# A change to a kernel

A Trainium2 kernel in Tile. Each change is traced through the code before it is run; then its result is given, and at the end why.

## The inputs

From the reference program:

~~~python
D_MODEL = 1024
BATCH = 1
SEQ = 256
DEPTH = 1
EPS = 1e-6
MLA_HEADS = 8
MLA_NOPE = 64
MLA_ROPE = 32
MLA_V = 64
MLA_QK = MLA_NOPE + MLA_ROPE
MLA_Q_LORA = 384
MLA_KV_LORA = 256
ROPE_THETA = 10000.0
Q_BLOCK = 128
GDN_HEADS = 8
GDN_DK = 64
GDN_DV = 64
CONV_WIDTH = 4
CHUNK = 64
MLA_OUT = MLA_HEADS * MLA_V
GDN_OUT = GDN_HEADS * GDN_DV
D_MIX = MLA_OUT + GDN_OUT
IN_SIZES = (MLA_Q_LORA, MLA_KV_LORA, MLA_ROPE,
            GDN_HEADS * GDN_DK, GDN_HEADS * GDN_DK, GDN_HEADS * GDN_DV,
            GDN_HEADS * GDN_DV, GDN_HEADS, GDN_HEADS)
IN_DIM = sum(IN_SIZES)
CONV_CH = 2 * GDN_HEADS * GDN_DK + GDN_HEADS * GDN_DV
N_EXPERTS = 32
TOP_K = 4
D_EXPERT = D_MODEL
SWIGLU_ALPHA = 1.702
SWIGLU_LIMIT = 7.0
EXPERT_BLOCK = 256
kernel_name = 'hybrid_mla_gdn_moe_adaln_block'
~~~

The reference program's inputs, by name, type and shape:

~~~text
x: float32 [1, 256, 1024]
c: float32 [1, 1024]
positions: int32 [1, 256]
ada_w: float32 [1, 1024, 6144]
ada_b: float32 [1, 6144]
norm1_g: float32 [1, 1024]
w_in: float32 [1, 1024, 2736]
q_norm_g: float32 [1, 384]
w_q_b: float32 [1, 384, 768]
kv_norm_g: float32 [1, 256]
w_kv_b: float32 [1, 256, 1024]
mla_out_g: float32 [1, 512]
conv_w: float32 [1, 4, 1536]
A_log: float32 [1, 8]
dt_bias: float32 [1, 8]
gdn_norm_g: float32 [1, 64]
w_out: float32 [1, 1024, 1024]
norm2_g: float32 [1, 1024]
router_w: float32 [1, 1024, 32]
router_b: float32 [1, 32]
w_gate_up: float32 [1, 32, 1024, 2048]
b_gate_up: float32 [1, 32, 2048]
w_down: float32 [1, 32, 1024, 1024]
b_down: float32 [1, 32, 1024]
final_g: float32 [1024]
~~~

## The kernel

This version passes the check below. Parts that the changes do not touch are left out, as marked.

~~~python
import numpy as np
from contextlib import ExitStack
import concourse.bass as bass
import concourse.tile as tile
from concourse import mybir
from concourse._compat import with_exitstack
F32 = mybir.dt.float32
F32R = mybir.dt.float32r
I32 = mybir.dt.int32
BF16 = mybir.dt.bfloat16
AF = mybir.ActivationFunctionType
OP = mybir.AluOpType
AX = mybir.AxisListType
PSUM = bass.MemoryType.PSUM
# ... lines 15 to 17 left out
NE = 32
CAP = 64
# ... lines 20 to 29 left out
NCONST = _n
# ... lines 31 to 36 left out
    same = (p[:, None] // 64) == (p[None, :] // 64)
# ... lines 38 to 70 left out
def layout(x, c, positions, ada_w, ada_b, norm1_g, w_in, q_norm_g, w_q_b, kv_norm_g, w_kv_b,
# ... lines 72 to 81 left out
    r = {
# ... lines 83 to 86 left out
        "ada_w": a["ada_w"][0],
# ... lines 88 to 100 left out
        "b_down": a["b_down"][0],
# ... lines 102 to 104 left out
class Arena:
    def __init__(self, t, places):
        self.t, self.places, self.holes = t, list(places), []
    def add(self, t, cols):
        self.holes.append((t, 0, cols))
    def alloc(self, n, low=False):
# ... lines 111 to 116 left out
        at = lo if low else hi - n
        self.holes.remove((t, lo, hi))
        for h in ((t, lo, at), (t, at + n, hi)):
            if h[2] > h[1]:
                self.holes.append(h)
        return Buf(t, at, n)
    def free(self, *bufs):
        for b in bufs if not self.places else ():
            t, lo, hi = b.t, b.at, b.at + b.n
            for h in list(self.holes):
# ... lines 127 to 129 left out
                elif h[0] is t and h[1] == hi:
                    hi = h[2]
                    self.holes.remove(h)
            self.holes.append((t, lo, hi))
    def take(self, b):
        t, lo, hi = next(h for h in self.holes if h[0] is b.t and h[1] <= b.at and b.at + b.n <= h[2])
        self.holes.remove((t, lo, hi))
        self.holes += [h for h in ((t, lo, b.at), (t, b.at + b.n, hi)) if h[2] > h[1]]
    def room(self, n):
        return sum((h[2] - h[1]) // n for h in self.holes)
class Buf:
    def __init__(self, t, at, n):
        self.t, self.at, self.n = t, at, n
        self.ap = t[:, at:at + n]
# ... lines 144 to 153 left out
        return self.b[self.i % len(self.b)].ap
    def free(self):
        self.mem.free(*self.b)
ARENA = 34816
PLACES = [3072, 7680, 20480, 15360, 9552, 25088, 6656, 21760, 10240, 0, 26112, 28160, 17056, 31744, 22528, 23040, 32768, 4608, 19456, 5120, 13824, 11264, 512, 25088, 7680, 2560, 16384, 18432, 29440, 20480, 2048, 27136, 7168, 4608, 3584, 14336, 8192, 22528, 26112, 27136, 11264, 3584, 6656, 19456, 5632, 2048, 25088, 26624, 32256, 28160, 512, 10240, 7680, 1024, 11264, 3072, 27136, 4608, 10240, 18432, 4608, 18432, 30720, 9216, 8192, 20480, 21504, 6656, 29696, 27136, 2048, 28160, 7680, 31744, 3072, 29184, 3584, 2048, 25088, 22784, 26368, 22528, 26112, 23040, 23552, 24576, 24064]
# ... lines 159 to 165 stand in the diff
          "B": [(r, 0, CAP // 2) for r in range(18, NE)]}
for _k in "BDBADBAADBAADBABB":
    ITEMS += [_kinds[_k].pop(0) for _ in range(2)]
assert not any(_kinds.values())
UNITS = []
for _n, (_r, _, _) in enumerate(ITEMS):
    if UNITS and ITEMS[UNITS[-1][0]][0] == _r:
        UNITS[-1].append(_n)
    else:
        UNITS.append([_n])
def plan_chunks():
    use = []
# ... lines 178 to 184 left out
def tile_hybrid_layer(ctx: ExitStack, tc: tile.TileContext, A, out: bass.AP):
    nc = tc.nc
    cst = ctx.enter_context(tc.tile_pool(name="cst", bufs=1))
# ... lines 188 to 190 left out
    al, fr = mem.alloc, mem.free
    def bank(i, n=1):
        return ps[:, 512 * i:512 * (i + n)]
    with tc.high_priority(offset=-15):
        class Banks:
            def __init__(self, *ids):
                self.ids, self.i = ids, 0
            def __call__(self, name=None):
                self.i += 1
                return bank(self.ids[(self.i - 1) % len(self.ids)])
        smalls = cst.tile([128, NSMALL], F32, name="smalls")
        used = [0]
    def sm(name, n):
        at = used[0]
        used[0] += n
        assert used[0] <= NSMALL
        return smalls[:, at:at + n]
# ... lines 208 to 216 left out
    def bc(ap, *shape):
        return ap.to_broadcast([ap.shape[0]] + list(shape))
    with tc.high_priority(offset=-247):
        V, S, PE, G = nc.vector, nc.scalar, nc.tensor, nc.gpsimd
# ... lines 221 to 228 left out
    def rstd(dst, src, scale):
        XA(dst, src, AF.Ln, bias=eps_t, scale=scale)
        XA(dst, dst, AF.Exp, scale=-0.5)
    with tc.high_priority(offset=240):
# ... lines 233 to 235 left out
    def mm3(o, a, b, start, stop):
        PE.matmul(o, a[0], b[0], start=start, stop=False, skip_group_check=True)
        PE.matmul(o, a[0], b[1], start=False, stop=False, skip_group_check=True)
        PE.matmul(o, a[1], b[0], start=False, stop=stop, skip_group_check=True)
    def split(hi, lo, src, eng=None):
        last_hi[0] = S.activation(hi, src, AF.Copy)
        (eng or V).tensor_tensor(lo, src, f32(hi), op=OP.subtract)
# ... lines 243 to 246 left out
    K = cst.tile([128, NCONST], F32, name="K")
    nc.scalar.dma_start(K[:, 0:129], A["consts"][:, 0:129])
    early = sm("early", 1137)
# ... lines 250 to 255 left out
    xt = xb.r("p (t d) -> p t d", t=2)
# ... lines 257 to 282 left out
    with tc.high_priority(offset=-35):
        ident = kc("ident")
        lt, leb, bones, tri = kc("lt"), kc("leb"), kc("bones"), kc("tri")
        cmask, le64, iota = kc("cmask"), kc("le64"), kc("iota")
        ones = sm("ones", 128)
# ... lines 288 to 296 left out
        XA(dst, src, AF.Exp, scale=-1.0)
        XA(dst, dst, AF.Ln, bias=1.0)
        XA(dst, dst, AF.Exp, scale=-1.0)
    with tc.high_priority(offset=60):
# ... lines 301 to 303 left out
        ss1, r1, cs = sm("ss1", 2), sm("r1", 2), sm("cs", 8)
        xTb, hTb, rTb = al(2048), al(2048), al(256)
        xT, hT, rT = xTb.r("p (k t) -> p k t", k=8), hTb.r("p (k t) -> p k t", k=8), rTb.ap
    with tc.high_priority(offset=25):
# ... lines 308 to 313 left out
    with tc.high_priority(offset=3):
# ... lines 315 to 319 left out
        V.tensor_scalar(kk, ang, 0.15915494309189535, MAGIC, op0=OP.mult, op1=OP.add)
        V.tensor_scalar(kk, kk, MAGIC, None, op0=OP.subtract)
# ... lines 322 to 415 left out
    with tc.high_priority(offset=-120):
# ... lines 417 to 434 left out
    t2 = Rot(mem, 512, 5)
# ... lines 436 to 438 left out
        S.activation(ac, src, AF.Identity, scale=cwc[:, 3, m:m + 1])
        for s in (1, 2, 3):
            V.scalar_tensor_tensor(ac[:, s:256], src[:, 0:256 - s], cwc[:, 3 - s, m:m + 1], ac[:, s:256], op0=OP.mult, op1=OP.add)
    with tc.high_priority(offset=430):
# ... lines 443 to 465 left out
    for m in range(4):
        sq = t2()
# ... lines 468 to 472 left out
    with tc.high_priority(offset=-60):
# ... lines 474 to 476 left out
    with tc.high_priority(offset=306):
        for dst, lo, sc in ((kk2, 0, -1.0), (kinv, 0, 0.5), (rq, 16, -0.5)):
            XA(dst.rearrange("p t h -> p (t h)"), ln2[:, lo:lo + 16], AF.Exp, scale=sc)
    with tc.high_priority(offset=120):
        V.tensor_scalar(rq, rq, 0.125, None, op0=OP.mult)
        t2.free()
        t2 = Rot(mem, 512, 2)
    with tc.high_priority(offset=4):
# ... lines 485 to 489 left out
        V.tensor_tensor(e2, e2, e1, op=OP.min)
# ... lines 491 to 493 left out
        XA(beta, bv, AF.Exp, scale=-1.0)
        V.tensor_scalar(beta, beta, 1.0, None, op0=OP.add)
        V.reciprocal(beta, beta)
        XA(e2, e2, AF.Ln, bias=1.0)
        V.scalar_tensor_tensor(e2, e1, 0.0, e2, op0=OP.max, op1=OP.add)
# ... lines 499 to 503 left out
        V.tensor_tensor(bhf, bhf, kk2, op=OP.mult)
        gha = gh.rearrange("p t q m -> p (t q m)")
        pg = lb()
        PE.matmul(pg[:, 0:16], leb, gha, start=True, stop=True)
        PE.matmul(pg[:, 16:32], lt, gha, start=True, stop=True)
        pg2 = lb()
    with tc.high_priority(offset=133):
        for c, p in ((0, pg), (1, pg2)):
            PE.matmul(p[:, 32:48], ones[c * 64:(c + 1) * 64, :], gha[c * 64:(c + 1) * 64], start=True, stop=True)
    egf = egs.rearrange("p a t h -> p (a t h)")
    XA(egf[:, 0:48], pg[:, 0:48], AF.Exp)
# ... lines 515 to 523 left out
    def pair():
        b = al(1024)
# ... lines 526 to 532 left out
    with tc.high_priority(offset=25):
        decIb, decI = pair()
        dMb, dM = pair()
    with tc.high_priority(offset=133):
# ... lines 537 to 543 left out
    qkTb, qkT = pair()
    MTb, MT = pair()
    for t in range(2):
# ... lines 547 to 554 left out
        for q in range(2):
            v = pk[q].rearrange("p (m s i) -> p s m i", m=4, s=2)
            cl = slice(q * 256, (q + 1) * 256)
# ... lines 558 to 561 left out
    with tc.high_priority(offset=120):
        fr(decIb, dMb)
    M2 = Banks(6, 7)
    tv = Rot(mem, 512, 1)
    VCb = al(1024)
    VC = VCb.r("p (m t) -> p m t", m=4)
    pv = [bank(4), bank(5)]
# ... lines 569 to 571 left out
                      vw[k // 4][:, (k % 4) * 512 + m * 128:(k % 4) * 512 + m * 128 + 128], hT[:, k], start=k == 0, stop=k == 7)
    with tc.high_priority(offset=-17):
        fr(*vwb)
        zw = load_vz(1, [slots.tile([128, 2048], F32, name=f"zs{i}", tag=f"slot{i}") for i in (2, 3)])
    with tc.high_priority(offset=-10):
# ... lines 577 to 620 stand in the diff
        for t in range(2):
            sq = tm2()
            S.activation(sq[:, 0:384], lat[:, t, 0:384], AF.Square, accum_out=sl[:, t, 0:1])
            sq = tm2()
            S.activation(sq[:, 0:256], lat[:, t, 384:640], AF.Square, accum_out=sl[:, t, 1:2])
    with tc.high_priority(offset=120):
        rstd(sl[:, :, 0], sl[:, :, 0], 1.0 / 384)
        rstd(sl[:, :, 1], sl[:, :, 1], 1.0 / 256)
    for t in range(2):
        S.activation(lat[:, t, 0:384], lat[:, t, 0:384], AF.Identity, scale=sl[:, t, 0:1])
        S.activation(lat[:, t, 384:640], lat[:, t, 384:640], AF.Identity, scale=sl[:, t, 1:2])
    with tc.high_priority(offset=-60):
        lTb = al(1280)
        lT = lTb.r("p (k t) -> p k t", k=5)
    for k in range(5):
        p = M2()
        for t in range(2):
            PE.transpose(p[:, t * 128:(t + 1) * 128], lat[:, t, k * 128:(k + 1) * 128], ident)
        col = qgc[:, k:k + 1] if k < 3 else kgc[:, k - 3:k - 2]
        S.activation(lT[:, k], p[:, 0:256], AF.Identity, scale=col)
    g16 = "p (g i) -> p g i"
    MDb, TTb, TNb = al(512), al(512), al(512)
    PPb = MDb
    T64b, T64 = pair()
    V.memset(T64b.ap, 0.0)
    MT16, T16 = MTb.r(g16, g=16), T64b.r(g16, g=16)
    with tc.high_priority(offset=183):
        for r in range(4):
            rs, cl = slice(32 * r, 32 * r + 32), slice(32 * (r % 2), 32 * (r % 2) + 32)
            for t in range(2):
                hs = slice(8 * t, 8 * t + 8)
                if r % 2:
                    S.activation(MDb.r(g16, g=16)[rs, hs], MT16[rs, hs, cl], AF.Copy)
                else:
                    V.tensor_copy(MDb.r(g16, g=16)[rs, hs], MT16[rs, hs, cl])
    with tc.high_priority(offset=-250):
        XXb, off = al(1024), al(512)
        X0b, X1b = Buf(XXb.t, XXb.at, 512), Buf(XXb.t, XXb.at + 512, 512)
        gi = "p (g h i) -> p i h g"
        V.tensor_tensor(X0b.r(g16, g=16), MDb.r(g16, g=16), kc("neg16")[:, None, :].to_broadcast([128, 16, 32]), op=OP.mult)
        G.tensor_tensor(off.r(g16, g=16), MDb.r(g16, g=16), kc("lev16")[:, None, :].to_broadcast([128, 16, 32]), op=OP.mult)
# ... lines 662 to 666 left out
    with tc.high_priority(offset=247):
        for i in range(1, 16):
            pr = X1b[:, 0:i * i].rearrange("p (c j) -> p c j", c=i)
            V.tensor_tensor(pr, Tn[:, 0:i, 0:i].rearrange("p j c -> p c j"), Mn[:, i, None, 0:i].to_broadcast([128, i, i]), op=OP.mult)
            V.tensor_reduce(Tn[:, i, 0:i], pr, axis=AX.X, op=OP.add)
    x1 = X1b.r("p (i a j) -> p i a j", i=16, a=2)
    with tc.high_priority(offset=120):
        for a in range(2):
            V.tensor_scalar(x1[:, :, a], Tn, kc("half16")[:, a:a + 1], None, op0=OP.mult)
    with tc.high_priority(offset=370):
# ... lines 677 to 679 left out
    def diag(o, a, b, t):
        for h in range(8):
            for r in range(4):
                rs, cl = slice(32 * r, 32 * r + 32), slice(256 * t + 32 * h, 256 * t + 32 * h + 32)
                PE.matmul(o[rs, 32 * h:32 * h + 32], a[rs, cl], b[rs, cl], start=True, stop=True, tile_position=(32 * r, 32 * r))
    for t in range(2):
        cl = slice(256 * t, 256 * t + 256)
        p = Gh[t]()
        diag(p, off, TNb, t)
        S.activation(PPb[:, cl], p[:, 0:256], AF.Copy)
# ... lines 690 to 693 left out
    for t in range(2):
        cl = slice(256 * t, 256 * t + 256)
        p = Gh[t]()
        for h in range(8):
            for c in range(2):
                lo, up = slice(64 * c, 64 * c + 32), slice(64 * c + 32, 64 * c + 64)
                ch = slice(256 * t + 32 * h, 256 * t + 32 * h + 32)
                PE.matmul(p[up, 32 * h:32 * h + 32], MT[t][lo, h * 64 + 32:h * 64 + 64], TNb[lo, ch], start=True, stop=True,
                          tile_position=(64 * c, 64 * c + 32))
        for c in range(2):
            up = slice(64 * c + 32, 64 * c + 64)
            S.activation(PPb[up, cl], p[up, 0:256], AF.Copy)
        p = Gh[t]()
        for h in range(8):
            for c in range(2):
                lo, up = slice(64 * c, 64 * c + 32), slice(64 * c + 32, 64 * c + 64)
                ch = slice(256 * t + 32 * h, 256 * t + 32 * h + 32)
                PE.matmul(p[lo, 32 * h:32 * h + 32], PPb[up, ch], TTb[up, ch], start=True, stop=True,
                          tile_position=(64 * c + 32, 64 * c))
        hs = slice(8 * t, 8 * t + 8)
        for r in range(4):
            rs, c32 = slice(32 * r, 32 * r + 32), slice(32 * (r % 2), 32 * (r % 2) + 32)
            S.activation(T16[rs, hs, c32], TTb.r(g16, g=16)[rs, hs], AF.Copy)
        for c in range(2):
            lo = slice(64 * c, 64 * c + 32)
# ... lines 719 to 726 left out
    Vtb, Vt = pair()
    Ktb, Kt = pair()
    vb = Banks(4, 5)
    with tc.issue_after(inv16.ins):
        for t in range(2):
            p = vb()
            for m in range(4):
                PE.transpose(p[:, m * 128:(m + 1) * 128], VC[:, m, t * 128:(t + 1) * 128], ident)
# ... lines 735 to 739 left out
            for m in range(4):
                PE.transpose(p[:, m * 128:(m + 1) * 128], QN[:, m, 0, t * 128:(t + 1) * 128], ident)
# ... lines 742 to 745 left out
    fr(VCb)
    with tc.high_priority(offset=-345):
        pz2 = [bank(6), bank(7)]
        cH, cL = hH, hL
        zb = al(1024)
# ... lines 751 to 754 left out
    with tc.issue_after(inv16.ins):
        for t in range(2):
            sg = tv()
            sigm(sg, pz2[t])
            V.tensor_mul(z[:, t], pz2[t], sg)
            G.tensor_tensor(z[:, t].rearrange("p (h d) -> p h d", h=8), z[:, t].rearrange("p (h d) -> p h d", h=8),
                            gg[:, None, :].to_broadcast([128, 8, 64]), op=OP.mult)
# ... lines 762 to 768 stand in the diff
        V.tensor_tensor(rw2, rw, G2c[:, :, None].to_broadcast([128, 8, NE]), op=OP.mult)
        p = bank(3)
# ... lines 771 to 776 stand in the diff
        for t in range(2):
            V.tensor_tensor(h8(TE[t]), h8(T64[t]), along(neg_eg[:, t]), op=OP.mult)
    with tc.high_priority(offset=-235):
        ob, og, kS = XXb, [X0b.ap, X1b.ap], off
        vn = [MDb.ap] * 2
        Ss = [TNb[:, 0:256], TNb[:, 256:512]]
        St = None
    for n in range(4):
        t, c = divmod(n, 2)
        r = slice(c * 64, c * 64 + 64)
        if n:
            pks = [bank(0), bank(1)]
# ... lines 789 to 795 left out
            S.activation(kS[r, 256:512], pks[1][r, 0:256], AF.Copy)
# ... lines 797 to 800 left out
        pu = bank(2)
        for i in range(8):
            cl = slice(i * 64, i * 64 + 64)
# ... lines 804 to 806 left out
        V.tensor_tensor(h8(vn[t][r]), h8(pu[r]), along(bhf[r, t]), op=OP.mult)
        if n < 3:
            pkv = bank(0)
            for m in range(4):
                for q in range(2):
                    cl = slice(q * 256 + m * 64, q * 256 + m * 64 + 64)
# ... lines 813 to 821 left out
        for i in range(8):
            cl = slice(i * 64, i * 64 + 64)
# ... lines 824 to 830 left out
    with tc.high_priority(offset=-3):
        fr(QNb, qkTb, T64b, Vtb, Ktb, MTb, MDb, TTb, TNb, off)
    with tc.high_priority(offset=35):
        with tc.issue_after(inv16.ins):
            qhb, khb, vtb = al(2048), al(2048), al(1024)
            qh, kh = qhb.r("p (h t) -> p h t", h=8), khb.r("p (h t) -> p h t", h=8)
            vt = vtb.r("p (t n) -> p t n", t=2)
            def rope(p):
                tm = tm2()
                raw, tm = tm[:, 0:256], tm[:, 256:512]
                S.activation(raw, p[:, 0:256], AF.Copy)
# ... lines 842 to 880 left out
    with tc.high_priority(offset=395):
# ... lines 882 to 888 left out
    with tc.high_priority(offset=120):
        for t in range(2):
            L = 128 * (t + 1)
            for m in range(4):
# ... lines 893 to 901 left out
                for q in range(2):
                    XA(s[:, q], pss[:, q], AF.Exp, bias=mx[:, q:q + 1], scale=SC, accum_out=su[:, q:q + 1])
# ... lines 904 to 906 left out
                p = bank(6)
                for q in range(2):
                    for b in range(t + 1):
                        PE.transpose(p[:, q * L + b * 128:q * L + b * 128 + 128], s[:, q, b * 128:(b + 1) * 128], ident)
                pt = ptr()[:, 0:2 * L]
                S.activation(pt, p[:, 0:2 * L], AF.Copy)
                po = bank(7)[:, m * 128:(m + 1) * 128]
                for q in range(2):
                    h = 2 * m + q
                    for b in range(t + 1):
                        PE.matmul(po[q * 64:(q + 1) * 64], vt[:, b, h * 64:(h + 1) * 64], pt[:, q * L + b * 128:q * L + b * 128 + 128],
                                  start=b == 0, stop=b == t, tile_position=(0, 64 * q))
                V.tensor_copy(oT[:, m, t * 128:(t + 1) * 128], po)
    with tc.high_priority(offset=117):
        pms = bank(4)[:, 0:256]
    for m in range(4):
        sq = tm2()
        S.activation(sq[:, 0:256], oT[:, m], AF.Square)
        PE.matmul(pms, ones, sq[:, 0:256], start=m == 0, stop=m == 3)
    rm = tm2()[:, 0:256]
    rstd(rm, pms, 1.0 / 512)
    with tc.high_priority(offset=-247):
# ... lines 929 to 932 left out
    with tc.high_priority(offset=-183):
        for t in range(2):
            sq = t2()
            V.tensor_mul(sq, og[t], og[t])
            V.tensor_reduce(so[:, t], h8(sq), axis=AX.X, op=OP.add)
# ... lines 938 to 941 left out
            on = t2()
            V.tensor_tensor(h8(on), h8(og[t]), along(so[:, t]), op=OP.mult)
            on2 = t2()
            V.tensor_tensor(on2.rearrange("p (m q d) -> p q m d", m=4, q=2), on.rearrange("p (q m d) -> p q m d", q=2, m=4),
                            z[:, t].rearrange("p (m q d) -> p q m d", m=4, q=2), op=OP.mult)
            p = bank(t)
            for m in range(4):
                PE.transpose(p[:, m * 128:(m + 1) * 128], on2[:, m * 128:(m + 1) * 128], ident)
            pm4 = p.rearrange("p (m t) -> p m t", m=4)
            split(cH[:, 4:8, t * 128:(t + 1) * 128], cL[:, 4:8, t * 128:(t + 1) * 128], pm4)
    pmx = [bank(0), bank(1), bank(2), bank(3)]
    def mix(dc):
        return pmx[dc // 2][:, (dc % 2) * 256:(dc % 2) * 256 + 256]
    wsp = {}
    with tc.high_priority(offset=145):
        for i in range(2, 5):
            FS[i] = slots.tile([128, 2048], F32R, name=f"fw{i}", tag=f"slot{i}")
    def addend(k, dc, start, stop):
        c = slice(dc * 128, dc * 128 + 128)
        mm3(mix(dc), (wsp[k][0][:, c], wsp[k][1][:, c]), (cH[:, k], cL[:, k]), start, stop)
    for n, k in enumerate((4, 5, 6, 7, 0, 1, 2, 3)):
        w = FS[2 + n % 3]
        split(w[:, 0:1024], w[:, 1024:2048], wob[k].ap, G if n < 4 else V)
        wsp[k] = (w[:, 0:1024], w[:, 1024:2048])
        for dc in range(8 if n < 6 else 0):
            addend(k, dc, n == 0 and dc % 2 == 0, False)
# ... lines 968 to 983 stand in the diff
        V.tensor_copy(pqS, pq2[:, 0:256])
        p = bank(6)
    with tc.high_priority(offset=-260):
        for t in range(2):
            PE.matmul(p[:, 64 + t:65 + t], pqS[:, t * 128:(t + 1) * 128], kc("rep4")[:, 0:1], start=True, stop=True)
            routed = PE.matmul(p[:, t * NE:(t + 1) * NE], plS[:, t * 128:(t + 1) * 128], kc("rep4"), start=True, stop=True)
    r2 = sm("r2", 2)
    rstd(r2, p[:, 64:66], 1.0 / D)
    lg, l2, M, W = c3("lg", 2, NE), c3("l2", 2, NE), c3("M", 2, NE), c3("W", 2, NE)
    with tc.high_priority(offset=395):
# ... lines 994 to 1009 stand in the diff
        tv.free()
        tm2.free()
        fr(XXb, zb, qhb, khb, vtb, oTb)
    with tc.high_priority(offset=-25):
        trib, onesb = K[:, 963:1027].bitcast(BF16), early[:, 1024:1088].bitcast(BF16)
        Mb = early[:, 1088:1120].bitcast(BF16).rearrange("p (t e) -> p t e", t=2)
        G.tensor_copy(trib, tri)
        G.tensor_copy(onesb, ones)
# ... lines 1018 to 1021 left out
    with tc.high_priority(offset=127):
        for t in range(2):
            V.match_replace(l2[:, t], v8[:, t], lg[:, t], -BIG)
    def spin(n, after, o=bank(2)):
        for _ in range(n):
            with tc.issue_after(after.ins):
                after = PE.matmul(o, ident, bgu, start=True, stop=True)
    spin(2, routed)
    V.tensor_tensor(Mb, l2, lg, op=OP.not_equal)
    pb = Banks(4, 5, 6, 7)
    pp, pq = pb("ppos"), bank(3)
# ... lines 1033 to 1035 left out
    V.tensor_tensor(M, l2, lg, op=OP.not_equal)
# ... lines 1037 to 1039 left out
    xb = al(2048)
    xt = xb.r("p (t d) -> p t d", t=2)
    for t in range(2):
        for q in range(2):
            p = px()
            for d in range(4):
                PE.transpose(p[:, d * 128:(d + 1) * 128], x2T[:, 4 * q + d, t * 128:(t + 1) * 128], ident)
            S.activation(xt[:, t, q * 512:(q + 1) * 512], p, AF.Copy)
    fr(xTb)
    chunks, chunk = plan_chunks(), {}
    regs = {}
    def expert(r):
        if r < STATIC:
            return slice(r, r + 1)
# ... lines 1054 to 1056 left out
    def pump(static=False):
        free = []
        while len(free) < len(chunks) and mem.room(2048) > 0 and not (static and chunks[len(free)][1] >= STATIC):
            free.append(al(2048, low=True))
        for b in [free[i] for i in LAND] if static else free:
            kind, r, k = chunks.pop(0)
            if kind == "gu":
                nc.sync.dma_start(b.ap, A["w_gate_up"][expert(r), k * 128:(k + 1) * 128, :].rearrange("a p n -> (a p) n"))
            elif r == ITEMS[-1][0]:
                na, c0, n = (4, 0, 512) if k < 2 else (8, 256 * k, 256)
                lo = 4 * k if k < 2 else 0
                for a in range(0, na, 4 if k == 3 else na):
                    m = 4 if k == 3 else na
                    nc.sync.dma_start(b.r("p (a n) -> p a n", a=na)[:, a:a + m],
                                      A["w_down"][expert(r), (lo + a) * 128:(lo + a + m) * 128, c0:c0 + n].rearrange("e (a p) n -> p (e a) n", p=128))
            else:
                nc.sync.dma_start(b.r("p (a n) -> p a n", a=2),
                                  A["w_down"][expert(r), k * 256:(k + 1) * 256, :].rearrange("e (a p) n -> p (e a) n", p=128))
            chunk[kind, r, k] = b
    xgb, yr, mt = Buf(mem.t, 25088, 1024), [Buf(mem.t, 22528, 512).ap, Buf(mem.t, 26112, 512).ap], Buf(mem.t, 23040, 2048)
    mt2 = [mt[:, i * 512:(i + 1) * 512] for i in range(4)]
    mt2b = mt2[0:2] + [early[:, 0:512], early[:, 512:768]]
    ohb = K[:, 707:963]
    pwb, pwt = rw2.rearrange("p k e -> p (k e)"), posi.bitcast(F32)
# ... lines 1081 to 1085 left out
        mem.add(slots.tile([128, 2048], F32, name=f"ws{i}", tag=f"slot{i}"), 2048)
    pump(static=True)
    PW, XT = pwb.rearrange("p (t n) -> p t n", t=2), xgb.r("p (k n) -> p k n", k=8)
    ACT = {}
    oh = ohb.rearrange("p (t n) -> p t n", t=2)
    def hot(eng, o, r, half, w, twice, sc):
        for t in range(2):
            at = (posB if half else pos)[:, t, r:r + 1] if r >= STATIC else pw[:, t, 0, r:r + 1]
            to, num = o[:, t], (iota if r >= STATIC else kc("iota1"))[:, 0:w]
            if twice and w < CAP:
                to, num = to.rearrange("p (c s) -> p c s", c=2), num[:, None, :].to_broadcast([128, 2, w])
            eng.tensor_scalar(to, num, at, sc[:, t], op0=OP.is_equal, op1=OP.mult)
    r2t = r2.rearrange("p (t a) -> p t a", t=2)
    def cols_of(n):
        at = ITEMS[n - 1][2] if n % 2 else 0
        return slice(at, at + ITEMS[n][2])
    def places(b, eng):
        for i, (r, half, w) in enumerate(ITEMS[2 * b:2 * b + 2]):
            if eng is V:
# ... lines 1105 to 1120 stand in the diff
        S.activation(sg, gt, AF.Sigmoid, scale=1.702)
        V.tensor_scalar(up, pgu[1], 7.0, -7.0, op0=OP.min, op1=OP.max)
        V.scalar_tensor_tensor(up, up, 1.0, gt, op0=OP.add, op1=OP.mult)
        V.tensor_mul(up, up, sg)
# ... lines 1125 to 1127 left out
    def gate_up(u, before=lambda k: None, after=lambda k: None):
        e, parts = ITEMS[UNITS[u][0]][0], []
        for n in UNITS[u]:
            m = ITEMS[n][2]
            pgu, nj = [pb("pgate"), pb("pup")] if m == CAP else [pb("pgu")], 128 // m
            parts.append((n, m, pgu, [(pgu[j // nj][j % nj * m:j % nj * m + m, :], j % nj * m) for j in range(4)]))
        for n, m, _, o in parts:
            for j in range(4):
                r = slice(32 * j, 32 * j + 32)
                PE.matmul(o[j][0], bc(permr[r, e:e + 1] if e >= STATIC else ident[r, 32 * j + e:32 * j + e + 1], m), bgu[r],
                          start=True, stop=False, tile_position=(32 * j, o[j][1]))
        for k in range(8):
            before(k)
            w = chunk["gu", e, k]
            for n, m, _, o in parts:
                for j in range(4):
                    PE.matmul(o[j][0], XT[:, k, cols_of(n)], w[:, j * 512:(j + 1) * 512], start=False, stop=k == 7, tile_position=(0, o[j][1]))
            fr(w)
            after(k)
            pump()
        for n, m, pgu, _ in parts:
            ACT[n] = swiglu(pgu, bufs_of(u, n)) if m == CAP else swiglu([pgu[0][0:64], pgu[0][64:128]], bufs_of(u, n), rows=64)
    def transp(u):
        for n in UNITS[u]:
            p, m = pb("pat"), 2 * ITEMS[n][2]
            for k in range(4):
                PE.transpose(p[:, k * m:(k + 1) * m], ACT[n][:, k * 128:(k + 1) * 128], ident[0:m, 0:m])
            at = bufs_of(u, n)[3][:, 0:4 * m]
            S.activation(at, p[:, 0:4 * m], AF.Copy)
            ACT[n] = at
            if n % 2:
                if pending:
                    scatter(pending.pop())
                p = pb("ppw")
                for t in range(2):
                    PE.transpose(p[:, t * 128:(t + 1) * 128], PW[:, t], ident)
                S.activation(pwt, p[:, 0:256], AF.Copy)
    def down(u):
        e, parts = ITEMS[UNITS[u][0]][0], []
        for n in UNITS[u]:
            m = ITEMS[n][2]
            parts.append((n, m, CAP // m, pb("pdn"), ACT[n].rearrange("p (q h s) -> p q h s", q=4, h=2)))
        for k in range(4):
            w = chunk["dn", e, k]
            for n, m, na, p, at in parts:
                for f in (2 * k, 2 * k + 1):
                    h, q = divmod(f, 4)
                    for b in range(2):
                        c = b * 64 + f % na * m
                        PE.matmul(p[c:c + m, :], at[:, q, h], w.r("p (a n) -> p a n", a=2)[:, f % 2, b * 512:(b + 1) * 512],
                                  start=f < na, stop=f >= 8 - na, tile_position=(0, c))
            fr(w)
            pump()
        for n, _, _, p, _ in parts:
# ... lines 1182 to 1192 stand in the diff
        yield
        po = pb("poff")
        for t in range(2):
            PE.matmul(po[0:NE, 0:1], mr[:, t], ones[:, 0:1], start=t == 0, stop=t == 1)
        nbt, nb = sm("nbt", 4), sm("nb", 1)
# ... lines 1198 to 1200 left out
        PE.matmul(po[:, 64:64 + NE], bc(nb[0:NE], 128), tri[0:NE, 0:NE], start=True, stop=True)
        PE.matmul(po[:, 128:128 + NE], bc(nb[0:NE], 128), leb[0:NE, 0:NE], start=True, stop=True)
# ... lines 1203 to 1207 left out
        V.tensor_scalar(mr, slot1, 0.0, None, op0=OP.is_ge)
        V.tensor_scalar(kb, slot1, 64.0, None, op0=OP.is_ge)
# ... lines 1210 to 1212 left out
        V.tensor_scalar(slot1, slot1, 1.0, None, op0=OP.add)
        V.tensor_tensor(ob, kb, bfrom[:, None, :].to_broadcast([128, 2, NE]), op=OP.add)
        V.tensor_scalar(ob, ob, 1.0, None, op0=OP.add)
        V.tensor_tensor(ob, ob, mr, op=OP.mult)
        V.tensor_scalar(ob, ob, 1.0, None, op0=OP.subtract)
        brank, boh, bexp = sm("brank", 1), sm("boh", NE), sm("bexp", 1)
        e = slice(0, NE)
        V.tensor_scalar(boh[e], bto[e], kc("ecol")[e], 0.0, op0=OP.is_le, op1=OP.add, accum_out=brank[e])
        V.tensor_scalar(boh[e], iota[e, 0:NE], brank[e], None, op0=OP.is_equal)
        PE.matmul(po[e, 192:192 + NE], bc(kc("ecol")[e], NE), perm[e], start=True, stop=True)
        V.tensor_tensor(boh[e], boh[e], po[e, 192:192 + NE], op=OP.mult)
        V.tensor_reduce(bexp[e], boh[e], axis=AX.X, op=OP.add)
        yield
        PE.matmul(po[0:1, 256:256 + NE], bexp[e], ident[e, e], start=True, stop=True)
# ... lines 1227 to 1233 left out
    NI = len(ITEMS)
    def ranks():
# ... lines 1236 to 1240 left out
        pi = bank(2)
# ... lines 1242 to 1247 left out
    def weights():
        V.tensor_scalar(nm, v8[:, :, 0], -1.0, None, op0=OP.mult)
        for t in range(2):
            S.activation(W[:, t], lg[:, t], AF.Exp, bias=nm[:, t:t + 1])
# ... lines 1252 to 1255 left out
            PE.matmul(pq[:, 0:NE], onesb, Mb[:, t], start=t == 0, stop=t == 1)
        for t in range(2):
            PE.matmul(pq[0:NE, NE:NE + 1], Mb[:, t], onesb[:, 0:1], start=t == 0, stop=t == 1)
        V.tensor_copy(pw[:, :, 1], W)
    places(0, V)
# ... lines 1261 to 1285 stand in the diff
                        kc("half")[0:2 * NE, :, None].to_broadcast([2 * NE, 2, NE]), op=OP.mult)
        yield
        for t in range(2):
            PE.matmul(pr[:, t * 64:(t + 1) * 64], pwT[0:2 * NE, t * 128:(t + 1) * 128], perm2[0:2 * NE], start=True, stop=True)
        prv = pr[:, 0:128].rearrange("p (t a r) -> p a t r", t=2, a=2)
        V.tensor_scalar(pos, prv[:, 0], 1.0, None, op0=OP.subtract)
        V.tensor_copy(wr, prv[:, 1])
        V.tensor_scalar(posB, pos, -float(CAP), None, op0=OP.add)
        yield
    pwT, perm2, permr = sm("pwT", 256), sm("perm2", 2 * NE), sm("permr", NE)
    pos, wr, posB = c3("pos", 2, NE), c3("wr", 2, NE), c3("posB", 2, NE)
    py = [[bank(2 * t + b) for b in range(2)] for t in range(2)]
# ... lines 1298 to 1304 stand in the diff
            nc.sync.dma_start(fg[1][0:1], A["final_g"])
    fg, over = [], []
# ... lines 1307 to 1319 stand in the diff
                    scatter(pending.pop())
            def behind(k):
                if u == 0 and k == 0:
                    next(ranking)
# ... lines 1324 to 1331 stand in the diff
            if u:
# ... lines 1333 to 1339 stand in the diff
                for b in range(2):
                    p = pb("pfg")
                    PE.matmul(p, ones[0:1], fg[1][0:1, b * 512:(b + 1) * 512], start=True, stop=True)
                    S.activation(fg[0][:, b * 512:(b + 1) * 512], p, AF.Copy)
                for t in range(2):
                    for b in range(2):
                        PE.matmul(py[t][b], ident, xt[:, t, b * 512:(b + 1) * 512], start=False, stop=False, skip_group_check=True)
    bfrom, bto, ob, slot1, bidx, ctr = over
    fgb, gtl = fg[0].ap, fg[1][:, 0:512]
    ots, fin = [al(1024) for _ in range(2)], al(1040)
    ss3, rs = fin[:, 1024:1030].rearrange("p (t k) -> p t k", t=2), fin[:, 1030:1032]
    GROUPS = [(0, 512), (512, 256), (768, 256)]
    for c0, n in GROUPS:
        for b in range(2):
            h, c = divmod(c0 + b * n // 2, 512)
            V.tensor_copy(gtl[b * 64:b * 64 + 64, c0 // 2:c0 // 2 + n // 2], gt2[h * 64:h * 64 + 64, c:c + n // 2])
    def squares(g):
        c0, n = GROUPS[g]
        y = [ps[:, 1024 * t + c0:1024 * t + c0 + n] for t in range(2)]
        S.activation(fin[:, 0:n], y[0], AF.Square, accum_out=ss3[:, 0, g:g + 1])
# ... lines 1360 to 1362 left out
    def gained(g):
        c0, n = GROUPS[g]
        c = slice(c0, c0 + n)
        V.tensor_tensor(ots[0][:, c], ps[:, c], fgb[:, c], op=OP.mult)
        (G if g < 2 else V).tensor_tensor(ots[1][:, c], ots[1][:, c], fgb[:, c], op=OP.mult)
    def store():
        V.tensor_reduce(rs, ss3, axis=AX.X, op=OP.add)
        rstd(rs, rs, 1.0 / D)
        gained(2)
        for t, c0, n in ((1, 0, 512), (0, 0, 512), (0, 512, 512), (1, 512, 256), (1, 768, 256)):
            o = ots[t][:, c0:c0 + n]
            if t and c0 < 768:
                S.activation(o, o, AF.Copy, scale=rs[:, t:t + 1])
# ... lines 1376 to 1379 left out
    at, ml = ACT[NI - 1].rearrange("p (q h s) -> p q h s", q=4, h=2), ITEMS[-1][2]
    na = CAP // ml
    with tc.manual_schedule(engines={mybir.EngineType.Activation}):
        S.activation(ss3[:, 0, 0:1], ACT[NI - 1][:, 0:1], AF.Square)
        S.preload_act_table_set("natural_log_exp_and_others")
        def down4(g):
# ... lines 1386 to 1388 left out
            p, nf = pb("pdn"), 8 // len(wb)
            for f in range(8):
                h, q = divmod(f, 4)
                w = wb[f // nf].r("p (a n) -> p a n", a=nf)[:, f % nf]
                for b in range(2):
                    o = b * 64 + f % na * ml
                    PE.matmul(p[o:o + ml, 0:n], at[:, q, h], w[:, b * n:(b + 1) * n], start=f < na, stop=f >= 8 - na, tile_position=(0, o))
            for b in range(2):
                r = slice(b * 64, b * 64 + 64)
                h, c = divmod(c0 + b * n, 512)
                V.tensor_mul(yr[h][64:128, c:c + n], p[r, 0:n], gtl[r, c0 // 2:c0 // 2 + n])
            fr(*wb)
        down4(0)
        for g in range(3):
# ... lines 1403 to 1406 left out
            for t in range(2):
                PE.matmul(py[t][h][:, c:c + n], pwt[:, t * 128:(t + 1) * 128], yr[h][:, c:c + n], start=False, stop=False, skip_group_check=True)
# ... lines 1409 to 1412 left out
    def overflow():
# ... lines 1414 to 1417 left out
        oh = ohb[:, 0:128].rearrange("p (t s) -> p t s", t=2)
# ... lines 1419 to 1421 left out
        with tc.For_i(0, nblocks, 1) as it:
# ... lines 1423 to 1448 left out
            for a in range(2):
                for h in range(2):
# ... lines 1451 to 1453 left out
                    for k in range(8):
                        PE.matmul(o, xg[:, k], wsl[k][:, j * 512:(j + 1) * 512], start=False, stop=k == 7,
                                  tile_position=(0, h * 64))
# ... lines 1457 to 1460 left out
            at = mt2[3]
            S.activation(at, p, AF.Copy)
            at = at.rearrange("p (q h s) -> p q h s", q=4, h=2)
# ... lines 1464 to 1502 left out
~~~

## The check

Each version is built for the chip and then run in the instruction-level simulator with its race detector on. The run must end, and the outputs must be finite and agree with the reference within bounds. A version can fail by a data race, a semaphore race, a deadlock, NaN or inf, wrong values, a read of memory that it has not written, or a refusal by the build. The simulator fills memory that was never written with NaN and refuses most reads of bytes that still belong to an earlier tile. Tile gives a tile its slot at its first write; tiles of one tag take their slots in the order in which the code first writes them, while other ready work may be reordered; a deadlock over slots is found when the kernel is built.

## Change 1, to the kernel above

~~~diff
--- before.py
+++ after.py
@@ -159,7 +159,6 @@
 NSLOT = 6
 NSMALL = 4062
 STATIC = 2
-GWAYS = [(0, "P"), (1, "A"), (2, "P"), (3, "A")]
 LAND = [11, 13, 12, 19, 0, 6, 9, 10, 7, 14, 15, 18, 8, 17, 16, 5, 3, 1, 2, 4]
 ITEMS = [(r, 0, CAP) for r in range(STATIC)]
 _kinds = {"D": [(r, h, CAP >> h) for r in range(2, 6) for h in range(2)], "A": [(r, 0, CAP) for r in range(6, 18)],
@@ -577,44 +576,32 @@
         gslot = [slots.tile([128, 2048], F32, name=f"gs{i}", tag=f"slot{i}") for i in range(NSLOT - 2, NSLOT)]
         cols = c3("cols", 3, 8)
         gt1c, sh2c, G2c = cols[:, 0], cols[:, 1], cols[:, 2]
-        accs = [al(1024), al(1024)]
-    def gemv(pair):
+        accsb = [al(1024), al(1024)]
+        accs = accsb[0][:, 0:512]
+    def gemv(v0):
+        p = bank(3)
         for k in range(8):
-            for s, (v, way) in enumerate(pair):
-                b, acc = gslot[s][:, k % 2 * 1024:k % 2 * 1024 + 1024], accs[s].ap
-                nc.sync.dma_start(b, A["ada_w"][k * 128:(k + 1) * 128, (2 + v) * 1024:(3 + v) * 1024])
-                if way == "P":
+            b = gslot[k % 2]
+            nc.sync.dma_start(b, A["ada_w"][k * 128:(k + 1) * 128, (2 + v0) * 1024:(4 + v0) * 1024])
+            with tc.high_priority(offset=400):
+                for s in range(2):
                     for j in range(4):
-                        PE.matmul(bank(3)[32 * j:32 * j + 32, 0:256], bc(cs[:, k:k + 1], 32), b[:, 256 * j:256 * j + 256],
-                                  start=k == 0, stop=k == 7, tile_position=(0, 32 * j))
-                elif way == "A":
-                    S.activation(b if k else acc, b, AF.Copy, scale=cs[:, k:k + 1])
-                    if k:
-                        G.tensor_tensor(acc, acc, b, op=OP.add)
-                elif k:
-                    (V if way == "V" else G).scalar_tensor_tensor(acc, b, cs[:, k:k + 1], acc, op0=OP.mult, op1=OP.add)
-                else:
-                    (V if way == "V" else G).tensor_scalar(acc, b, cs[:, k:k + 1], None, op0=OP.mult)
-                if v == 3 and not k:
-                    G.tensor_tensor(acc[0:1], acc[0:1], rowb[0:1], op=OP.add)
-        for s, (v, way) in enumerate(pair):
-            p, acc = bank(3), accs[s]
-            if way == "P":
-                S.activation(acc[:, 0:256], p[:, 0:256], AF.Copy)
-            if v == 3:
-                return s
-            if way == "P":
-                for i in range(2):
-                    PE.transpose(p[:, 256 + i * 128:384 + i * 128], acc[:, i * 128:(i + 1) * 128], ident)
-                o = p[:, 256:512:32].rearrange("p (i j) -> p j i", i=2)
-            else:
-                for m in range(8):
-                    PE.matmul(p[:, m:m + 1], acc[:, m * 128:(m + 1) * 128], ones[:, 0:1], start=True, stop=True)
-                o = p[:, 0:8].rearrange("p (j i) -> p j i", j=4)
+                        c = s * 1024 + 256 * j
+                        PE.matmul(p[32 * j:32 * j + 32, s * 256:s * 256 + 256], bc(cs[:, k:k + 1], 32), b[:, c:c + 256],
+                                  start=not k and not s, stop=k == 7, tile_position=(0, 32 * j), skip_group_check=True)
+        if v0:
+            for j in range(4):
+                PE.matmul(p[32 * j:32 * j + 32, 256:512], ones[0:1, 0:32], rowb[0:1, 256 * j:256 * j + 256],
+                          start=False, stop=True, tile_position=(0, 32 * j), skip_group_check=True)
+        S.activation(accs, p, AF.Copy)
+        for s in range(1 if v0 else 2):
+            v = v0 + s
+            for i in range(2):
+                PE.transpose(p[:, s * 256 + i * 128:s * 256 + i * 128 + 128], accs[:, s * 256 + i * 128:s * 256 + i * 128 + 128], ident)
+            o = p[:, s * 256:s * 256 + 256:32].rearrange("p (i j) -> p j i", i=2)
             V.tensor_tensor(cols[:, v].rearrange("p (j i) -> p j i", j=4), o,
                             abc[:, 16 + 8 * v:24 + 8 * v].rearrange("p (j i) -> p j i", j=4), op=OP.add)
-    with tc.high_priority(offset=28):
-        gemv(GWAYS[0:2])
+    gemv(0)
     sl = c3("sl", 2, 2)
     tm2 = Rot(mem, 512, 2)
     with tc.high_priority(offset=-120):
@@ -762,7 +749,7 @@
     with tc.high_priority(offset=-183):
         rowb = al(1024)
         nc.sync.dma_start(rowb[0:1], A["gt2_b"])
-        gacc = accs[gemv(GWAYS[2:4])]
+        gemv(2)
         fr(rowb)
         V.scalar_tensor_tensor(G2c, G2c, 1.0, n2c, op0=OP.add, op1=OP.mult)
         rw2 = c3("rw2", 8, NE)
@@ -771,6 +758,12 @@
     for k in range(8):
         PE.matmul(p[:, 0:NE], bc(sh2c[:, k:k + 1], 128), rw[:, k], start=k == 0, stop=k == 7)
     V.tensor_tensor(rb, rb, p[:, 0:NE], op=OP.add)
+    gt2 = K[:, 129:641]
+    for j in range(4):
+        r = slice(64 * (j // 2), 64 * (j // 2) + 64)
+        PE.matmul(p[r, j % 2 * 256:j % 2 * 256 + 256], bc(ident[:, 32 * j:32 * j + 1], 64), accs[:, 256:512], start=True, stop=True,
+                  tile_position=(0, r.start))
+    S.activation(gt2, p, AF.Copy)
     with tc.high_priority(offset=-70):
         TE = MT
     with tc.high_priority(offset=250):
@@ -968,16 +961,17 @@
     fr(*wob.values())
     x2T = xT
     pl, pq2 = bank(4), bank(5)
+    def sq4(d):
+        return t2.b[d % 4 // 2][:, d % 2 * 256:d % 2 * 256 + 256]
     for dc in range(8):
         addend(2, dc, False, False)
         addend(3, dc, False, True)
         V.scalar_tensor_tensor(x2T[:, dc], mix(dc), gt1c[:, dc:dc + 1], x2T[:, dc], op0=OP.mult, op1=OP.add)
-        sq = t2()[:, 0:256]
-        S.activation(sq, x2T[:, dc], AF.Square)
-        j = dc % 4
-        js = slice(32 * j, 32 * j + 32)
-        PE.matmul(pl[js, 0:256], rw2[:, dc], x2T[:, dc], start=dc < 4, stop=dc > 3, tile_position=(0, 32 * j))
-        PE.matmul(pq2[js, 0:256], ones[:, 0:32], sq, start=dc < 4, stop=dc > 3, tile_position=(0, 32 * j))
+        S.activation(sq4(dc), x2T[:, dc], AF.Square)
+        for o, a, b in ((pl, lambda d: rw2[:, d], lambda d: x2T[:, d]), (pq2, lambda d: ones[:, 0:32], sq4)) if dc % 4 == 3 else ():
+            for d in range(dc - 3, dc + 1):
+                js = slice(32 * (d % 4), 32 * (d % 4) + 32)
+                PE.matmul(o[js, 0:256], a(d), b(d), start=dc < 4, stop=dc > 3, tile_position=(0, js.start))
     with tc.high_priority(offset=180):
         plS, pqS = t2()[:, 0:256], t2()[:, 0:256]
         S.activation(plS, pl[:, 0:256], AF.Copy)
@@ -994,16 +988,11 @@
         for t in range(2):
             V.scalar_tensor_tensor(lg[:, t], p[:, t * NE:(t + 1) * NE], r2[:, t:t + 1], rb, op0=OP.mult, op1=OP.add)
     with tc.high_priority(offset=117):
-        bd, gt2 = early[:, 0:1024], K[:, 129:641]
-        nc.sync.dma_start(bd[NE:2 * NE], A["b_down"])
-    with tc.high_priority(offset=-138):
+        bd = [early[NE + 64 * b:2 * NE + 64 * b, 0:512] for b in range(2)]
         for b in range(2):
-            p, c = bank(7), slice(b * 512, (b + 1) * 512)
-            PE.matmul(p, ones, gacc[:, c], start=True, stop=True)
-            S.activation(gt2[b * 64:b * 64 + 64], p[b * 64:b * 64 + 64], AF.Copy)
-            V.tensor_tensor(bd[NE:2 * NE, c], bd[NE:2 * NE, c], p[NE:2 * NE], op=OP.mult)
+            nc.sync.dma_start(bd[b], A["b_down"][:, b * 512:(b + 1) * 512])
     with tc.high_priority(offset=-240):
-        fr(*accs)
+        fr(*accsb)
         sr.free()
         ptr.free()
         t2.free()
@@ -1105,16 +1094,17 @@
                 hot(V, oh[:, :, cols_of(2 * b + i)], r, half, w, False, r2t)
             else:
                 hot(G, PW[:, :, i * CAP:(i + 1) * CAP], r, half, w, True, (wr if r >= STATIC else W)[:, :, r:r + 1])
-    def fetch(k, o, c):
-        for t in range(2):
-            PE.matmul(o, xt[:, t, k * 128:(k + 1) * 128], oh[:, t, c], start=t == 0, stop=t == 1)
-        S.activation(XT[:, k, c], o, AF.Identity, bias=sh2c[:, k:k + 1], scale=G2c[:, k:k + 1])
+    def fetch(k, o, n):
+        for t in range(2):
+            PE.matmul(o, xt[:, t, k * 128:(k + 1) * 128], oh[:, t, 0:n], start=t == 0, stop=t == 1)
+    def fetched(k, o, n):
+        S.activation(XT[:, k, 0:n], o, AF.Identity, bias=sh2c[:, k:k + 1], scale=G2c[:, k:k + 1])
     def gather(b):
         n = cols_of(2 * b + 1).stop
-        for q in range(2):
-            p = pb("pgx")
-            for k in range(4 * q, 4 * q + 4):
-                fetch(k, p[:, k % 4 * n:k % 4 * n + n], slice(0, n))
+        p = [pb("pgx"), pb("pgx")]
+        for f in (fetch, fetched):
+            for k in range(8):
+                f(k, p[k // 4][:, k % 4 * n:k % 4 * n + n], n)
     def swiglu(pgu, bufs, rows=128):
         gt, sg, up = [b[0:rows] for b in bufs[0:3]]
         V.tensor_scalar(gt, pgu[0], 7.0, None, op0=OP.min)
@@ -1182,11 +1172,12 @@
             for b in range(2):
                 r = slice(b * 64, b * 64 + 64)
                 V.tensor_mul(yr[b][n % 2 * 64:n % 2 * 64 + 64], p[r], gt2[r])
-    pending = []
+    pending, started = [], []
     def scatter(b):
+        started.append(b)
         for t in range(2):
             for b in range(2):
-                PE.matmul(py[t][b], pwt[:, t * 128:(t + 1) * 128], yr[b], start=False, stop=False, skip_group_check=True)
+                PE.matmul(py[t][b], pwt[:, t * 128:(t + 1) * 128], yr[b], start=len(started) == 1, stop=False, skip_group_check=True)
     def blocks():
         mr = c3("mr", 2, NE)
         V.tensor_scalar(mr, pos, 0.0, None, op0=OP.is_ge)
@@ -1261,25 +1252,24 @@
     weights()
     places(0, G)
     pg = [pb("pgx"), pb("pgx")]
-    def fetch1(i, k):
-        at = 256 * i + k // 2 * 64
-        fetch(k, pg[k % 2][:, at:at + 64], slice(i * CAP, (i + 1) * CAP))
+    def fetch1(k):
+        o = pg[k % 2][:, k // 2 * 128:k // 2 * 128 + 128]
+        fetch(k, o, 128)
+        fetched(k, o, 128)
     def before(k):
-        if k == 0:
-            fetch1(0, 0)
-        if k < 7:
-            fetch1(0, k + 1)
-        if k:
-            fetch1(1, k - 1)
-        if k == 7:
-            fetch1(1, 7)
+        if k < 6:
+            fetch1(k + 2)
         if k == 0:
             next(ranking)
     def by_rank():
-        pT, pr = pb("ppwT"), pb("prank")
+        pT = pb("ppwT")
+        pr = pT[:, 256:512]
         for t in range(2):
             PE.transpose(pT[0:2 * NE, t * 128:(t + 1) * 128], pw[:, t].rearrange("p a e -> p (a e)"), ident)
         V.tensor_copy(pwT[0:2 * NE], pT[0:2 * NE, 0:256])
+        S.activation(pwT[3 * NE:4 * NE], pT[NE:2 * NE, 0:256], AF.Copy)
+        for b in range(2):
+            V.tensor_tensor(bd[b], bd[b], gt2[NE + 64 * b:2 * NE + 64 * b], op=OP.mult)
         PE.matmul(pr[:, 128:128 + NE], kc("rep")[0:NE], perm[0:NE], start=True, stop=True)
         V.tensor_copy(permr, pr[:, 128:128 + NE])
         V.tensor_tensor(perm2[0:2 * NE].rearrange("p (a r) -> p a r", a=2), permr[0:2 * NE, None, :].to_broadcast([2 * NE, 2, NE]),
@@ -1298,7 +1288,7 @@
     def bias():
         for t in range(2):
             for b in range(2):
-                PE.matmul(py[t][b], pwT[NE:2 * NE, t * 128:(t + 1) * 128], bd[NE:2 * NE, b * 512:(b + 1) * 512], start=True, stop=False, skip_group_check=True)
+                PE.matmul(py[t][b], pwT[NE + 64 * b:2 * NE + 64 * b, t * 128:(t + 1) * 128], bd[b], start=False, stop=False, skip_group_check=True)
     def gain(k):
         if k == 0:
             fg.extend([al(1024), al(1024)])
@@ -1307,13 +1297,19 @@
     ranking, ranked, blocking = ranks(), by_rank(), blocks()
     NU = len(UNITS)
     with tc.manual_schedule(engines={mybir.EngineType.PE, mybir.EngineType.SP}):
+        fetch1(0)
+        fetch1(1)
         for u in range(NU):
             b = UNITS[u][-1] // 2
             def between(k):
                 if u == 0:
                     before(k)
-                if u == 1 and k in (1, 4):
+                if u == 1 and k == 1:
+                    transp(0)
+                if u == 1 and k in (2, 5):
                     next(ranked)
+                if u == 3 and k == 4:
+                    bias()
                 if u == 4 and k in (1, 3, 5, 7):
                     next(blocking)
                 if pending and k == 1:
@@ -1324,8 +1320,6 @@
                 if UNITS[u][0] == NI - 4:
                     gain(k)
             gate_up(u, between, behind)
-            if u == 1:
-                bias()
             if UNITS[u][-1] % 2 and b + 1 < NI // 2:
                 places(b + 1, V)
                 gather(b + 1)
@@ -1333,7 +1327,8 @@
                 down(u - 1)
                 if UNITS[u - 1][-1] % 2:
                     pending.append(b)
-            transp(u)
+            if u:
+                transp(u)
             if UNITS[u][-1] % 2 and b + 1 < NI // 2:
                 places(b + 1, G)
             if u == NU - 3:
~~~

### Trace

1. Hunks in order.
- `GWAYS` is removed.
- `gemv(v0)`: one [128, 2048] DMA per k into `gslot[k % 2]`, two groups in `bank(3)` (columns 0:256 and 256:512), a `rowb` matmul, `accs` = 512 columns of `accsb[0]`.
- `gemv(2)` replaces `gacc`.
- `gt2 = K[:, 129:641]` is built earlier, from `accs[:, 256:512]` through `bank(3)`.
- `sq4` packs four squares into the two `t2` buffers; the `pl` and `pq2` matmuls are batched at dc = 3 and 7.
- `bd` becomes `early[32:64, 0:512]` and `early[96:128, 0:512]`; its scaling by `gt2` moves to `by_rank`.
- `fetch` is split into `fetch` and `fetched`.
- `scatter` carries the `start` of `py`.
- `fetch1(k)` is 128 wide; `pr` shares the bank of `pT`; `pwT[96:128]` gets a copy.
- `bias` has `start=False` and moves to u = 3, k = 4; `transp(0)` moves to u = 1, k = 1; `next(ranked)` to k = 2 and 5.

2. Do the two `gemv` groups clear each other's bits? The Trainium skill, "PSUM — Partial Sum Buffer", states that a first matmul clears the written-bits of the whole bank on the quadrants it writes, and that a later matmul without the flag overwrites where the bit is clear. At k = 0, s = 0, j = 0..3 each start clears quadrant j. At k = 0, s = 1 the columns 256:512 have clear bits and are overwritten. For k = 1..7 both add. `start=not k and not s` closes it. The `rowb` matmul, `ones[0:1, 0:32]` against `rowb[0:1, 256j:256j+256]`, adds the bias row to all 32 partitions of quadrant j. `S.activation(accs, p, AF.Copy)` copies all 512 columns before the transposes overwrite them.

3. Indices. Transpose i puts element 256j + 128i + q at partition q, column s·256 + 128i + 32j. The step-32 slice read as `(i j)` and turned to `j i` gives index 2j + i, which is column block m. v = 0, 1 from `gemv(0)`, v = 2 from `gemv(2)`. The `ada_w` columns are 2048:4096 and 4096:6144, so the last vector ends at 6 × 1024.

4. `gt2`. For j = 0..3, `ident[:, 32j]` picks partition 32j of `accs[:, 256:512]`, which holds elements 256j:256j+256. It lands on rows 64·(j//2) onward, columns (j%2)·256. Rows 0:64 hold elements 0:512 and rows 64:128 hold 512:1024, as `gt2[r]` in `down` needs. The second start in a quadrant clears bits only; nothing accumulates there. `p` is `bank(3)`, and `rb` reads `p[:, 0:NE]` first in code order.

5. Does the earlier write of `K[:, 129:641]` destroy constants still in use? It now comes before the chunk loop and the attention. `kc` maps names to columns in left-out lines. The printed `K[:, 0:129]` load, `ohb = K[:, 707:963]` and `trib = K[:, 963:1027]` show that K is reused as scratch, but they do not say which constants sit in 129:641. The readers of `cmask` are left out as well. The layout cannot be formed, so this stays open as a route to wrong values.

6. Arena. `PLACES` is unchanged, so the sequence of `al` calls must be unchanged. Both versions call `al(1024)` twice for the accumulators, and `sq4` uses `t2.b` without allocating. The count matches.

7. `sq4`. `t2 = Rot(mem, 512, 2)` has two buffers. d = 0, 1 go to `b[0]` columns 0:256 and 256:512, d = 2, 3 to `b[1]`. At dc = 3 the matmuls for d = 0..3 start on quadrants 0..3; at dc = 7, d = 4..7 add and stop. The squares for d = 4..7 are written after the dc = 3 reads in code order. Eight `t2()` calls vanish, an even number, so `plS` and `pqS` keep their buffers.

8. Who starts `py`? `down(u - 1)` and `pending.append(b)` follow `if u:`. Units 0 and 1 are items 0 and 1. At the end of u = 2, `UNITS[1][-1]` = 1 is odd and `pending` is filled. The order string opens with B, so unit 2 is item 2 (even; its `transp` does not scatter) and unit 3 is item 3. At u = 3, k = 1, `if pending and k == 1` runs the first `scatter` with `len(started) == 1`, writing all 128 partitions × 512 columns of banks 0 to 3. `bias()` at k = 4 follows and adds. The bias survives.

9. Does `transp(0)` still find and feed its data? `ACT[0]` is set at the end of `gate_up(0)`; `down(0)` runs after `gate_up(1)`, later than u = 1, k = 1. Rotation of `pb` over banks 4 to 7: `gate_up(1)` takes x and x+1, `transp(0)` takes x+2, `pT` takes x+3. Neither lands on the open `pgu` banks; merging `pr` into `pT` keeps the count at four. `pr[:, 128:160]` is bank column 384:416 and `pr[:, 0:128]` is 256:384, disjoint from `pT[:, 0:256]`, each a single matmul.

10. `fetch1`. `XT` is 128 columns per k. k = 0, 1 are fetched before the loop, and `before(k)` fetches k + 2 for k = 0..5, so k = 7 is ready at trip 5. Output k sits in `pg[k % 2]` at column (k//2)·128, at most 384:512. `gate_up(0)` takes the two banks after `pg`. In `gather`, each two-matmul group closes before the next start in its bank, so the partial sums are whole when `fetched` reads them.

11. Operands of the new `bd` path. `V.tensor_tensor(bd[b], bd[b], gt2[...])` has both inputs at partition 32 (b = 0) or 96 (b = 1), and `gt2` holds the right half on those rows. `pwT[96:128]` is written by the new copy before `bias`. `mt2b` uses `early[:, 0:512]`, which overlaps `bd` at partitions 32:64 and 96:128, and `bias` now reads `bd` at u = 3, k = 4 instead of after `gate_up(1)`. `bufs_of`, which hands out `mt2b`, is left out. `gate_up` calls it per item, and the first unit with two items is the D unit (2,0), (2,1), items 4 and 5, unit 4, which follows u = 3.

12. Is the b = 1 `bias` matmul legal? Its operands are `pwT[96:128, ...]` and `early[96:128, 0:512]`, with no `tile_position`. The Trainium skill, "TensorE: Matmul & The Clock Gate", states that the tile position must equal the operands' start partition, one of 0, 32, 64 or 96, so row 96 is allowed by the hardware. Every printed matmul that starts at 96 (`diag`, the `bgu[r]` seed) passes `tile_position`; those without it start at 0, 32 or 64. Whether the position is derived for 96 is not printed. A second question: row tiles 32 and 96 write `py[t][0]` and `py[t][1]`, different banks, so these two row tiles share no bank; row tile 32 into bank 0 follows full-height matmuls.

13. Weighing. Steps 2 to 4 and 6 to 10 close on printed lines, and no certain fault is shown. Open points in the order met: a refusal at partition 96 (step 12), overwritten constants (step 5), `bd` overlap (step 11). The riskiest new access that can be traced is `bias` adding into `py` without a start, closed by `start=len(started) == 1` at u = 3, k = 1. The forecast is a pass, with moderate confidence.

Verdict before the run: it passes the check (chance of passing: 57 in 100).

### Result

The version passed the check.

## Why change 1 passed

A near version failed with a data race:

~~~text
PsumBankConflict: PSUM bank conflict (core 0): PE WRITE(ps_64) and the earlier PE WRITE(ps_64) both use PSUM bank 3, partitions 0-31, and nothing orders them: the earlier instruction is PE instruction #1091 and engine PE is only synchronized with PE instructions through #1089. PSUM collision: two Tensor Engine matmuls from different row tiles (stationary operands at SBUF partitions 0 and 32, tiling mode 32x64) write the same PSUM bank quadrant (partitions 0-63 and 0-63) without ordering. The PE array runs different row tiles of one tiling mode concurrently; on trn2 this is NRT error 1004 (PSUM_COLLISION) at 4 or more fp32 columns per matmul and silently wrong sums at 1-2 columns.
[cut]
~~~

From that version to this one:

~~~diff
--- before.py
+++ after.py
@@ -762,6 +762,6 @@
     for j in range(4):
         r = slice(64 * (j // 2), 64 * (j // 2) + 64)
-        PE.matmul(p[r, j % 2 * 256:j % 2 * 256 + 256], ones[32 * j:32 * j + 1, 0:64], accs[32 * j:32 * j + 1, 256:512], start=True, stop=True,
-                  tile_position=(32 * j, r.start))
+        PE.matmul(p[r, j % 2 * 256:j % 2 * 256 + 256], bc(ident[:, 32 * j:32 * j + 1], 64), accs[:, 256:512], start=True, stop=True,
+                  tile_position=(0, r.start))
     S.activation(gt2, p, AF.Copy)
     with tc.high_priority(offset=-70):
~~~

The weakest place is the loop that builds `gt2` in `bank(3)`. Trips j = 0 and 1 both write partitions 0:64, at columns 0:256 and 256:512; trips 2 and 3 do the same on 64:128. The Trainium skill, "PSUM — Partial Sum Buffer", states that matmuls from different row tiles of one tiling mode collide in one bank and quadrant; the message gives the same rule.

The near version read `ones[32 * j:32 * j + 1, 0:64]` with `tile_position=(32 * j, r.start)`, so each trip was its own row tile. The message names bank 3, stationary operands at partitions 0 and 32, mode 32x64 and outputs 0-63 twice: likely j = 0 and 1. PE was synchronized only through #1089, and the earlier write is #1091. Disjoint columns do not help.

This version selects the row with `bc(ident[:, 32 * j:32 * j + 1], 64)` against all of `accs[:, 256:512]`, at `tile_position=(0, r.start)`. All four matmuls span 128 rows, so only column tiles differ. The zeros of the selector meet written data, because `S.activation(accs, p, AF.Copy)` fills all 128 partitions. `diag` also sends several row tiles into one bank, but `o[rs, ...]` gives each its own quadrant. A chip run: not run.

The trace in hindsight. Steps 2 and 8, on the `start` flags, carried the forecast. Step 4 got the values of `gt2` right but never asked about row tiles there; step 12 asked only for `bias`, which step 13 named riskiest, missing `tile_position=(0, r.start)`.

Step 9 is false in "each a single matmul": `pr[:, 0:128]` takes two matmuls of 64 columns, t = 0 and 1, each its own group. Step 12's list of printed matmuls that start at 96 leaves out the one that reads `PPb[up, ch]` (96:128 at c = 1); it passes `tile_position` too, so the step's point holds.

Steps 5 and 11 rested on left-out lines (`kc`, `bufs_of`), step 12 on unprinted builder behaviour. The pass settles them for the check: the build accepted partition 96 without `tile_position`, and neither the early `K[:, 129:641]` write nor the `bd` overlap spoiled the outputs.

To carry over. When a change adds consecutive matmuls that write one PSUM bank on the same partitions, list each one's row tile (the stationary operand's start partition) and output quadrant. Different row tiles of one tiling mode on one bank and quadrant, with nothing to order them, collide even at disjoint columns; a full-height selector from `ident` keeps them in one row tile.
